# A change to a kernel

A Trainium2 kernel in Tile. Each change is traced through the code before it is run; then its result is given, and at the end why.

## The inputs

From the reference program:

~~~python
D_MODEL = 1024
BATCH = 1
SEQ = 256
DEPTH = 2
N_MIXERS = 2
N_MLSTM = (DEPTH + 1) // 2
N_HGRN = DEPTH // 2
CHUNK = 64
M_HEADS = 8
M_DV = D_MODEL // M_HEADS
M_DQK = M_DV // 2
M_QK = M_HEADS * M_DQK
M_V = M_HEADS * M_DV
M_PROJ = 2 * M_QK + 2 * M_V + 2 * M_HEADS
CONV_K = 4
IGATE_CAP = 15.0
HG_EXPAND = 128
HG_HEADS = D_MODEL // HG_EXPAND
HG_DK = HG_EXPAND
HG_DV = D_MODEL // HG_HEADS
HG_PROJ = 2 * HG_HEADS * HG_DK + 2 * D_MODEL
D_FF = 2816
N_EXPERTS = 8
TOP_K = 2
D_FF_EXPERT = D_FF // 2
EPS = 1e-6
NEG = -1e30
F_FLOOR = 1e-30
DEPTH_2 = 1
MEM_LEN = 256
MOBA_HEADS = 8
MOBA_HEAD_DIM = 64
MOBA_BLOCK = 256
MOBA_TOPK = 3
FOX_HEADS = 8
FOX_HEAD_DIM = 64
MEM_HEADS = 4
MEM_HEAD_DIM = 128
Q_BLOCK = 128
ROPE_THETA = 500000.0
ROPE_FRACTION_DIV = 4
N_BRANCHES = 3
D_FF_2 = ((-((-8 * D_MODEL) // 3)) + 255) // 256 * 256
NORM_EPS = 1e-6
MOBA_WIDTH = MOBA_HEADS * MOBA_HEAD_DIM
FOX_WIDTH = FOX_HEADS * FOX_HEAD_DIM
MEM_WIDTH = MEM_HEADS * MEM_HEAD_DIM
def setup_inputs(seed=0):
    out = dict(first_inputs(seed))
    for name, value in second_inputs(seed + 1).items():
        if name != "x":
            out[name + "_2"] = value
    return out
def setup_inputs(seed=0):
    import zlib
    import numpy as np
    out = dict(_drawn_inputs(seed))
    spreads = {}
    factors = {'norm1_w': 3.685,
     'norm2_w': 2.859,
     'm_i_bias': 8.0,
     'm_conv_b': 8.0,
     'm_norm_w': 6.537,
     'h_norm_w': 4.588,
     'g_q_moba_2': 4.199,
     'g_k_moba_2': 5.651,
     'g_q_fox_2': 4.697,
     'g_k_fox_2': 4.615,
     'g_q_mem_2': 8.0,
     'g_k_mem_2': 8.0,
     'g_mem_2': 5.847,
     'b_forget_2': 32.272}
    for name, (base, spread) in spreads.items():
        noise = np.random.default_rng([zlib.crc32(name.encode()), seed]).standard_normal(out[name].shape)
        drawn = base * np.exp(spread * noise) if base else spread * noise
        out[name] = jnp.asarray(drawn.astype(out[name].dtype))
    for name, factor in factors.items():
        out[name] = (out[name] * factor).astype(out[name].dtype)
    return out
~~~

## The kernel

This version passes the check below. Parts that the changes do not touch are left out, as marked.

~~~python
from collections import deque
from contextlib import ExitStack, contextmanager
from functools import partial
import numpy as np
import concourse.bacc as bacc
import concourse.bass as bass
import concourse.tile as tile
from concourse import mybir
from concourse.bass_utils import run_bass_kernel_spmd
F32 = mybir.dt.float32
F32R = mybir.dt.float32r
BF16 = mybir.dt.bfloat16
I32 = mybir.dt.int32
U32 = mybir.dt.uint32
AF = mybir.ActivationFunctionType
ALU = mybir.AluOpType
AX = mybir.AxisListType
P = 128
S = 256
D = 1024
DC = D // P
EPS = 1e-6
WHOLE = {0, 1, 2, 12}
FF = 2816
NE = 8
FFE = 1408
BIG = 1e30
TINY = 2.0 ** -60
def _cols(v):
    v = np.asarray(v).reshape(-1, P)
    return np.ascontiguousarray(v.T)
def _padcol(v):
    out = np.zeros((P, 1), np.float32)
    out[: v.shape[0], 0] = v
    return out
def _constants():
# ... lines 37 to 52 left out
    for n in range(7):
        L = 1 << n
# ... lines 55 to 76 left out
_CST, _CSTOFF = _constants()
def _vectors(i):
    parts = {
# ... lines 80 to 94 left out
        "gq_fox": _cols(np.tile(i["g_q_fox_2"][0], 2)),
        "gk_fox": _cols(np.tile(i["g_k_fox_2"][0], 2)),
# ... lines 97 to 106 left out
    return np.ascontiguousarray(np.concatenate(list(parts.values()), axis=1)), off
def _by_chunk(w):
    return np.ascontiguousarray(np.asarray(w).reshape(DC, P, -1).transpose(1, 0, 2).reshape(P, -1))
def _gate_weights(w):
    out = np.zeros((D, 40), np.float32)
    out[:, 0:8] = w[:, 3072:3080]
    out[:, 32:40] = w[:, 3080:3088]
    return _by_chunk(out)
def _transposed(x):
    return np.ascontiguousarray(np.asarray(x).reshape(S, DC, P).transpose(2, 1, 0).reshape(P, DC * S))
class Kernel:
    def __init__(self, ctx, tc, a, voff, out, tap=None):
# ... lines 119 to 121 left out
        pool = lambda name, **k: ctx.enter_context(tc.tile_pool(name=name, bufs=1, **k))
# ... lines 123 to 129 left out
        self.tiles, self.wide = 0, False
# ... lines 131 to 133 left out
    def t(self, pool, shape, tag, bufs=1, dt=F32):
        self.uid += 1
        return pool.tile(shape, dt, tag=tag, name=f"{tag}_{self.uid}", bufs=bufs)
    def bank(self, tag="ps"):
        return self.t(self.pp, [P, 512], tag, 4)
    def mm(self, out, l, r, start):
        self.last_mm = self.nc.tensor.matmul(out, l, r, start=start, stop=True, skip_group_check=True).ins
    def mm3(self, out, l, r, start):
        self.mm(out, l[0], r[0], start)
        if len(l) == 1:
            return
        self.mm(out, l[0], r[1], False)
        self.mm(out, l[1], r[0], False)
    def act(self, out, in_, f, **k):
        return self.nc.scalar.activation(out, in_, f, **k)
    def stt(self, out, in0, scalar, in1, op0, op1):
        return self.nc.vector.scalar_tensor_tensor(out, in0=in0, scalar=scalar, in1=in1, op0=op0, op1=op1)
    def tt(self, out, a, b, op):
        return self.nc.vector.tensor_tensor(out, a, b, op=op)
    def ts(self, out, a, s1, op0, s2=None, op1=None):
        if op1 is None:
            self.nc.vector.tensor_scalar(out, a, s1, None, op0=op0)
        else:
            self.nc.vector.tensor_scalar(out, a, s1, s2, op0=op0, op1=op1)
    def split(self, hi, lo, src):
        return self.act(hi, src, AF.Copy), self.tt(lo, src, hi.bitcast(F32), ALU.subtract)
    def raw(self, src, tag="raw"):
        t = self.t(self.wp, list(src.shape), tag, self.raws[tag])
        self.last_dma = self.nc.sync.dma_start(t, src).ins
        return t
    def tiles_t(self, w, c0, n=512, nk=DC):
        wv = w.rearrange("(k p) n -> p k n", p=P)
        return [wv[:, k0 : k0 + 4, c0 : c0 + n] for k0 in range(0, nk, 4)]
# ... lines 167 to 169 left out
        def ffn(wg, wu, wd, n):
            late = []
            for c0 in range(0, n, 512):
                m = min(512, n - c0)
                yield from t(wg, c0, m) + t(wu, c0, m) + late
                wv = wd.rearrange("(f p) n -> p f n", p=P)
                late = [wv[:, f : min(f + 2, (c0 + m) // P), :] for f in range(c0 // P, (c0 + m) // P, 2)]
            yield from late
        def columns(name, *starts):
            for c0 in starts:
                yield from t(a[name], c0)
# ... lines 181 to 195 left out
    def load(self):
        src = next(self.plan, None)
        if src is not None:
            self.tiles += 1
            self.loaded.append(self.raw(src, "raw2" if self.wide and self.tiles % 3 == 0 else "raw"))
        return src is not None
    def prepare(self, n):
        while len(self.ready) < n and (self.loaded or self.load()):
            self.ready.append(self.parts(self.loaded.popleft()))
    def weights(self, ahead=True):
        self.prepare(1)
        hl = self.ready.popleft()
        if ahead:
            self.prepare(self.depth)
        return hl
    @contextmanager
    def behind(self, *instructions):
        with ExitStack() as es:
            for ins in instructions:
                es.enter_context(self.tc.issue_after(ins))
            yield
    def parts(self, raw):
        self.taken += 1
        if self.taken - 1 in WHOLE:
            return (raw,)
        first = self.hold.pop() if self.hold else ()
        return self.parts_of(raw, first if isinstance(first, tuple) and first else (first, first))
    def parts_of(self, raw, behind):
        shape = list(raw.shape)
        hi = self.t(self.wp, shape, "whi", 3, F32R)
        lo = self.t(self.wp, shape, "wlo", 3, F32R)
        n = shape[1]
        step = max(1, n // 2)
        for k, first in zip(range(0, n, step), behind):
            with self.behind(*first):
                self.split(hi[:, k : k + step, :], lo[:, k : k + step, :], raw[:, k : k + step, :])
        return hi, lo
    def cst(self, name):
        g, o, n = _CSTOFF[name]
        return self.csts[g][:, o : o + n]
    def load_cst(self, pool, g):
        src = self.a[f"cst_{g}"]
        self.csts[g] = self.t(pool, list(src.shape), f"cst_{g}")
        self.nc.scalar.dma_start(self.csts[g], src)
    def vec(self, name, lo=0, n=None):
        o, w = self.voff[name]
        return self.vect[:, o + lo : o + lo + (n or w - lo)]
# ... lines 243 to 255 left out
    def like(self, hl, act, k):
        return [x[:, k, :] for x in act] if len(hl) == 2 else (self.full[:, k, :],)
    def proj_t(self, act, n=512, nk=DC, between=None, ends=None):
        nb = n // P
        banks = [self.bank("acc").rearrange("p (a s) -> p a s", a=2) for _ in range((nb + 1) // 2)]
# ... lines 261 to 263 left out
            def product(k, cb):
                return (
                    banks[cb // 2][:, cb % 2, :],
                    [x[:, k, cb * P : (cb + 1) * P] for x in hl],
                    self.like(hl, act, k0 + k),
                    k0 + k == 0 and cb % 2 == 0,
                )
# ... lines 271 to 280 left out
        return banks
    def proj_tok(self, act, between=None):
        banks = [self.bank("acc") for _ in range(2)]
        for k0 in (0, 4):
            hl = self.weights()
            for k in range(4):
                for tt in range(2):
                    self.mm3(
                        banks[tt],
                        [x[:, tt * P : (tt + 1) * P] for x in self.like(hl, act, k0 + k)],
                        [x[:, k, :] for x in hl],
                        k0 + k == 0,
                    )
                if between:
                    between(0.25)
        return banks
# ... lines 297 to 310 left out
    def mean_rsqrt(self, pool, sums, n, tag):
        v = self.t(pool, list(sums.shape), tag + "v", 2)
        self.ts(v, sums, 1.0 / n, ALU.mult, EPS, ALU.add)
        return self.rsqrt(pool, v, tag)
    def spread(self, out, col, start):
        self.mm(out, col.to_broadcast([P, P]), self.cst("ident"), start)
    def token_sums(self, out, sq, start, by=None):
        by = self.cst("ones")[:, 0:1] if by is None else by
        for tt in range(2):
            self.mm(out[:, tt, :], sq[:, tt * P : (tt + 1) * P], by, start and tt == 0)
    def stat_begin(self, tag="ps", second=None, together=6):
        self.second, self.together = second, together
        self.stbank = self.bank(tag)
        self.st = self.stbank[:, 0 : 2 if second is None else 4].rearrange("p (a b) -> p a b", a=2)
        self.stn = 0
    def stat_add(self, chunk, c=0):
        self.square(chunk, c)()
    def square(self, chunk, c=0):
        n, self.stn = self.stn, self.stn + 1
        together, by = (self.together, None) if self.second is None else (1, self.second[:, c, :])
        sq = self.t(self.tp, [P, S], "sq", 4)
        self.act(sq, chunk, AF.Square)
        if n < together:
            if n > 0:
                self.last_add = self.nc.gpsimd.tensor_tensor(sq, self.squares, sq, op=ALU.add).ins
            self.squares = sq
            if n < together - 1:
                return lambda: None
        return lambda: self.token_sums(self.st, sq, n == together - 1, by)
    def stat_end(self, busy=False):
        r = self.stat_tokens()
        if busy:
            self.idle_products(5)
        ps = self.stat_spread(r)
        if busy:
            with self.behind(self.last_mm):
                self.idle_products(3)
        return ps
    def idle_products(self, n):
        for _ in range(n):
            self.mm(self.stbank[:, S:], self.cst("ident"), self.x[:, 0, :], True)
    def stat_tokens(self):
        n = 1 if self.second is None else 2
        v = self.t(self.tp, [P, 2, n], f"st{n}v", 2)
        self.ts(v[:, :, 0], self.st[:, :, 0], 1.0 / D, ALU.mult, EPS, ALU.add)
        if n == 2:
            self.ts(v[:, :, 1], v[:, :, 0], EPS, ALU.mult)
            self.stt(v[:, :, 1], self.st[:, :, 1], 1.0 / D, v[:, :, 1], ALU.mult, ALU.add)
        return self.rsqrt(self.tp, v, f"st{n}")
    def stat_spread(self, r):
        n = r.shape[2]
        ps = self.bank()[:, : n * S].rearrange("p (a s) -> p a s", a=n)
        for i in reversed(range(n)):
            for tt in range(2):
                self.spread(ps[:, i, tt * P : (tt + 1) * P], r[:, tt, i : i + 1], i == n - 1 and tt == 0)
        return ps[:, 0, :] if n == 1 else ps
    def act_tiles(self):
        return [self.t(self.cp, [P, DC, S], "act_hi", 1, F32R), self.t(self.cp, [P, DC, S], "act_lo", 1, F32R)]
# ... lines 369 to 386 left out
    def scaled(self, x, g, tiles=None):
        hi, lo = tiles or self.act_tiles()
        for c in range(DC):
            self.act(hi[:, c, :], x[:, c, :], AF.Copy, scale=g[:, c : c + 1])
            last = self.stt(lo[:, c, :], x[:, c, :], g[:, c : c + 1], hi[:, c, :].bitcast(F32), ALU.mult, ALU.subtract)
        self.last_normed = [last.ins]
        self.hold = [] if tiles else [[last.ins]] * 3
        return hi, lo
    def held_factor(self, ps):
        r = self.t(self.rest, [P, S], "factor")
        self.act(r, ps, AF.Copy)
        return r
    def ada_tile(self, layer, j, tag="raw2"):
        w = self.t(self.wp, [P, 2, D], tag, self.raws[tag])
        self.nc.sync.dma_start(w, self.a["ada_w"][layer, 2 * j : 2 * j + 2].rearrange("c p k -> p c k"))
        o = layer * 48 + 2 * j
        with self.behind(*self.ada_behind):
            for i in range(2):
                last = self.nc.vector.scalar_tensor_tensor(
                    w[:, i, :], in0=w[:, i, :], scalar=1.0, in1=self.cond, op0=ALU.mult, op1=ALU.mult,
                    accum_out=self.mod[:, o + i : o + i + 1],
                )
            self.tt(self.mod[:, o : o + 2], self.mod[:, o : o + 2], self.vec("ada_b", o, 2), ALU.add)
        return last.ins
    def ada_until(self, n):
        while self.ada_now < n:
            self.ada_tile(self.ada_now // 24, self.ada_now % 24)
            self.ada_now += 1
    def ada_step(self, amount):
        self.ada_owed += amount
        while self.ada_owed >= 1:
            self.ada_owed -= 1
            self.ada_until(min(self.ada_now + 1, 48))
# ... lines 420 to 424 left out
        def normed(chunks):
            for c in chunks:
                t = self.t(self.tp, [P, S], "sq", 4)
                self.stt(t, x[:, c, :], g[:, c : c + 1], r, ALU.mult, ALU.mult)
                self.act(self.full[:, c, :], t, AF.Identity, bias=shift[:, c : c + 1])
        for j in range(4):
            self.ada_tile(0, j, "raw2" if j % 2 else "raw")
            last = self.ada_tile(0, 4 + j, "raw")
# ... lines 433 to 448 left out
    def mod_part(self, layer, i):
        o = layer * 48 + i * 8
        return self.mod[:, o : o + 8]
    def gain(self, layer, i, w):
        g = self.t(self.cp, [P, 8], f"gain{layer}{i}", 1)
        self.stt(g, self.mod_part(layer, i), 1.0, w, ALU.add, ALU.mult)
        return g
    def resid(self, ps, c, gate):
        chunk = self.x[:, c, :]
        if gate is None:
            resid = self.tt(chunk, ps, chunk, ALU.add)
        else:
            resid = self.stt(chunk, ps, gate[:, c : c + 1], chunk, ALU.mult, ALU.add)
        self.last_resid = resid.ins
        return self.square(chunk)
    def out_proj(self, act, gate, between=None, also=None):
        self.stat_begin()
        self.depth = 2
        def chunk(ps, c):
            sums = self.resid(ps, c, gate)
            def products():
                if also:
                    also(c)
                sums()
            return products
        for g in range(2):
            self.proj_t(act, between=between, ends=lambda banks, cb: chunk(banks[cb // 2][:, cb % 2, :], 4 * g + cb))
    def ffn(self, act, gate=None, between=None, factor=None):
# ... lines 477 to 484 left out
                def product(j, cb):
                    return (
                        down[0][cb // 2][:, cb % 2, :],
                        [x[:, j, cb * P : (cb + 1) * P] for x in hl],
                        hs[i + j],
                        first and i + j == 0 and cb % 2 == 0,
                    )
# ... lines 492 to 505 left out
        with self.tc.tile_pool(name="ffn", bufs=1) as pool:
# ... lines 507 to 549 left out
    def conditions(self, pool):
        self.cond = self.t(pool, [P, D], "cond")
        for half in range(2):
            ps = self.bank()
            for i in range(4):
                self.spread(ps[:, i * P : (i + 1) * P], self.vec("c", half * 4 + i, 1), i == 0)
            self.act(self.cond[:, half * 512 : (half + 1) * 512], ps, AF.Silu)
    def load_small(self, pool, name, plain=False):
        src = self.a[name]
        n = src.shape[1] // DC
        w = self.t(pool, [P, DC * n], name)
        self.nc.scalar.dma_start(w, src)
        if plain:
            return (w.rearrange("p (k n) -> p k n", k=DC),)
        hl = [self.t(pool, [P, DC, n], name + x, 1, F32R) for x in "hl"]
        with self.behind(*self.last_normed):
            self.split(*[x.rearrange("p k n -> p (k n)") for x in hl], w)
        return hl
    def small(self, out, hl, act):
        for k in range(DC):
            self.mm3(out, [x[:, k, :] for x in hl], self.like(hl, act, k), k == 0)
    def head_norm(self, pool, banks, heads, dst, scale, gain=None, by=None):
        nc = self.nc
        hd = 512 // heads
        ss = self.t(pool, [P, 2, heads], f"ss{heads}", 2)
        for tt in range(2):
            sq = self.t(self.tp, [P, 512], "sg", 2)
            square = self.act(sq, banks[tt], AF.Square, scale=1.0 if by is None else by[:, tt, :])
            total = nc.vector.tensor_reduce(ss[:, tt, :], sq.rearrange("p (h d) -> p h d", h=heads), axis=AX.X, op=ALU.add)
        self.last_squares = square.ins, total.ins
        r = self.mean_rsqrt(pool, ss, hd, f"r{heads}")
        if by is not None:
            self.tt(r, r, by.to_broadcast([P, 2, heads]), ALU.mult)
        for tt in range(2):
            y = self.t(self.tp, [P, 512], "h", 2)
            yv = y.rearrange("p (h d) -> p h d", h=heads)
            self.tt(yv, banks[tt].rearrange("p (h d) -> p h d", h=heads), r[:, tt, :].unsqueeze(2).to_broadcast([P, heads, hd]), ALU.mult)
            if gain is not None:
                self.tt(yv, yv, gain.unsqueeze(1).to_broadcast([P, heads, hd]), ALU.mult)
                tab = lambda n: self.cst(n)[:, tt * 8 : tt * 8 + 8].unsqueeze(1).to_broadcast([P, heads, 8])
                a, b, c, d = (self.t(pool, [P, heads, 8], n) for n in ("ra", "rb", "rc", "rd"))
                x1, x2 = yv[:, :, 0:8], yv[:, :, 8:16]
# ... lines 592 to 598 left out
            for c in range(4):
                nc.tensor.transpose(ps[:, c * P : (c + 1) * P], y[:, c * P : (c + 1) * P], self.cst("ident"))
            self.act(dst[:, :, tt * P : (tt + 1) * P], ps.rearrange("p (c t) -> p c t", c=4), AF.Copy, scale=scale)
    def run(self):
        nc, a, tc = self.nc, self.a, self.tc
# ... lines 604 to 606 left out
        with tc.tile_pool(name="cond", bufs=1) as pool:
# ... lines 608 to 612 left out
            with tc.tile_pool(name="mlstm", bufs=1) as mlstm:
# ... lines 614 to 630 left out
            with tc.tile_pool(name="hgrn", bufs=1) as hgrn:
                act = self.normed(x, self.stat_end(True), self.gain(1, 1, self.vec("n1", 8, 8)), self.mod_part(1, 0))
                act = self.hgrn(hgrn, act)
            self.ada_until(48)
        self.wide = False
        with tc.tile_pool(name="moe", bufs=1) as pool:
            kv = self.ctx.enter_context(tc.tile_pool(name="memkv", bufs=1, side="right"))
            self.mk = self.t(kv, [P, 4, S], "mk")
            self.mv = self.t(kv, [P, 2, 512], "mv")
            self.route_begin(pool)
            mem = self.memory_norm(pool)
            self.out_proj(act, self.mod_part(1, 2), also=self.route_add)
            self.tap("x3", x)
            self.moe(pool, mem)
        self.wide = False
        self.tap("x4", x)
        self.rest = self.ctx.enter_context(tc.tile_pool(name="rest", bufs=1, side="right"))
        g = self.t(self.rest, [P, 8], "gmix")
        self.tt(g, self.vec("final"), self.vec("g_mix"), ALU.mult)
        act = self.scaled(x, g)
        by = self.t(self.rest, [P, 2, 2], "by")
        nc.vector.tensor_copy(by, self.stat_tokens())
        self.attention(act, by)
        self.tap("x5", x)
        act = self.scaled(x, self.vec("g_ffn"))
        with self.behind(*self.last_normed):
            r = self.stat_tokens()
        down = self.ffn(act, factor=lambda: self.held_factor(self.stat_spread(r)))
        ov = self.out.rearrange("p (c s) -> p c s", c=DC)
        for b in range(4):
            self.tt(x[:, 2 * b : 2 * b + 2, :], down[b], x[:, 2 * b : 2 * b + 2, :], ALU.add)
            nc.sync.dma_start(ov[:, 2 * b : 2 * b + 2, :], x[:, 2 * b : 2 * b + 2, :])
    def memory_norm(self, pool):
        m = self.raw(self.a["memT"].rearrange("p (c s) -> p c s", c=DC))
        self.stat_begin()
        for c in range(DC):
            self.stat_add(m[:, c, :])
        tiles = [self.t(pool, [P, DC, S], n, 1, F32R) for n in ("yeh", "yel")]
        return self.scaled(m, self.vec("g_mem"), tiles), self.stat_tokens()
    def memory(self, pool, act, by):
        keys = self.proj_tok(act)
        products = self.last_mm
        self.head_norm(pool, keys, 4, self.mk, self.vec("gk_mem"), by=by)
        E = mybir.EngineType
        for engine, last in zip((E.PE, E.SP, E.Activation, E.DVE), (products, self.last_dma) + self.last_squares):
            with self.behind(last):
                self.tc.mark_branch_hint_location("overflow", "LikelyTaken", [engine])
        for tt, bank in enumerate(self.proj_tok(act)):
            self.act(self.mv[:, tt, :], bank, AF.Copy, scale=by[:, tt, :])
    def log_sigmoid(self, pool, f, tag):
        e = self.t(pool, [8, S], tag + "e")
        out = self.t(pool, [8, S], tag + "o")
        self.stt(e, f, -1.0, f, ALU.mult, ALU.max)
        self.act(e, e, AF.Exp, scale=-1.0)
        self.act(e, e, AF.Ln, bias=self.one[:8, 0:1])
        self.stt(out, f, 0.0, e, ALU.min, ALU.subtract)
        return out
    def two_rows(self, pool, rows, tag):
        both = self.t(pool, [P, S], tag, 1, F32R)
        self.nc.gpsimd.memset(both.bitcast(F32), 0.0)
        self.act(both[0:8, :], rows, AF.Copy)
        self.tt(both[32:40, :], rows, both[0:8, :].bitcast(F32), ALU.subtract)
        return both
    def row(self, out, both, h, start):
        self.mm(out, self.pick[:, h : h + 1].to_broadcast([P, P]), both, start)
    def running_sum(self, out, in_):
        n = in_.shape[0]
        self.nc.vector.tensor_tensor_scan(out, self.one[:n, :], in_, 0.0, op0=ALU.mult, op1=ALU.add)
    def mlstm(self, pool, act):
        nc, a = self.nc, self.a
        self.load_cst(pool, "mlstm")
        gate_w = self.load_small(pool, "gate_w", True)
        q = self.t(pool, [P, 4, S], "q")
        k = self.t(pool, [P, 4, S], "k")
        v = self.t(pool, [P, 2, D], "v")
        so = self.t(pool, [P, DC, S], "so")
        num = self.t(pool, [P, DC, S], "num")
        work = deque()
        def step(f):
            self.ada_step(f * 1.1)
            if work:
                work.popleft()()
        def convolved(g, dst):
            for b, bank in enumerate(self.proj_t(act, between=step if g else None)):
                for j in range(2):
                    cb = g * 4 + b * 2 + j
                    y = self.t(pool, [P, S], "conv", 2)
                    src = bank[:, j, :]
                    tap = lambda n: self.vec("conv_w", n * 8 + cb, 1)
                    self.act(y, src, AF.Identity, scale=tap(3), bias=self.vec("conv_b", cb, 1))
                    for n in range(3):
                        d = 3 - n
                        self.stt(y[:, d:], src[:, : S - d], tap(n), y[:, d:], ALU.mult, ALU.add)
                    self.act(dst[:, b * 2 + j, :], y, AF.Silu)
# ... lines 725 to 728 left out
        li, fp, bsum, u, mrun, floor = (row(n) for n in ("li", "fp", "bsum", "u", "mrun", "floor"))
        self.ts(li, gp[0:8, :S], self.vec("i_bias")[:8, :], ALU.add)
        nc.vector.tensor_copy(fp, gp[32:40, :S])
        self.ts(fp, fp, self.vec("f_bias")[:8, :], ALU.add)
        self.act(li, li, AF.Tanh, scale=1.0 / 15.0)
        lf = self.log_sigmoid(pool, fp, "lf")
        self.running_sum(bsum, lf)
        self.stt(u, li, 15.0, bsum, ALU.mult, ALU.subtract)
        nc.vector.tensor_tensor_scan(mrun, u, u, 0.0, op0=ALU.max, op1=ALU.max)
        self.tt(floor, bsum, mrun, ALU.add)
        self.act(floor, floor, AF.Exp, scale=-1.0)
        cols = self.t(pool, [P, 2, 2, 8], "cols")
        cps = self.bank()
        for n, src in enumerate((u, floor)):
            for sc in range(2):
                o = n * 16 + sc * 8
                nc.tensor.transpose(cps[:, o : o + 8], src[:, sc * P : (sc + 1) * P], self.cst("ident")[:8, :8])
        nc.vector.tensor_copy(cols.rearrange("p a b c -> p (a b c)"), cps[:, :32])
        low = self.cst("low")
        decay = []
        mrows = self.two_rows(pool, mrun, "mrows")
        def decay_of(h):
            pm = self.bank()
            self.row(pm[:, :S], mrows, h, True)
            e = self.t(pool, [P, 384], "e", 8)
            self.stt(e[:, 0:S], pm[:, :S], cols[:, 0, 0, h : h + 1], low, ALU.subtract, ALU.max)
            self.stt(e[:, S:384], pm[:, P:S], cols[:, 0, 1, h : h + 1], low[:, :P], ALU.subtract, ALU.max)
            self.act(e, e, AF.Exp, scale=-1.0)
            decay.append(e)
        work.extend(partial(decay_of, h) for h in range(8))
        convolved(1, k)
        probs = []
        def scores_of(c):
            pair = [(self.bank(), q[o : o + 64, c, :], k[o : o + 64, c, :]) for o in (0, 64)]
            for ps, qh, kh in pair:
                self.mm(ps[:, 0:S], kh[:, 0:P], qh, True)
            for ps, qh, kh in pair:
                self.mm(ps[:, S : S + P], kh[:, P:S], qh[:, P:S], False)
            for ps, qh, kh in pair:
                p = decay[len(probs)]
                self.stt(p, ps[:, :384], 0.125, p, ALU.mult, ALU.mult)
                probs.append(p)
        for c in range(4):
            work.extend(([lambda: None] * 3 if c == 0 else [lambda: None]) + [partial(scores_of, c)])
        for g in range(2):
            for tt, bank in enumerate(self.proj_tok(act, between=step)):
                self.act(v[:, tt, g * 512 : (g + 1) * 512], bank, AF.Copy)
        sums = self.bank()[:, :32].rearrange("p (n a h) -> p n a h", n=2, a=2)
        def values_of(h):
            p = probs[h]
            pn = self.bank()
            vh = v[:, :, h * P : (h + 1) * P]
            self.mm(pn[:, :S], vh[:, 0, :], p[:, :S], True)
            self.mm(pn[:, P:S], vh[:, 1, :], p[:, S:384], False)
            self.token_sums(sums[:, 0, :, h : h + 1], p[:, :S], h == 0)
            self.mm(sums[:, 0, 1, h : h + 1], p[:, S:384], self.cst("ones")[:, 0:1], False)
            sq = self.t(self.tp, [P, S], "sq", 4)
            self.act(sq, pn[:, :S], AF.Square)
            self.token_sums(sums[:, 1, :, h : h + 1], sq, False)
            self.last_num = self.act(num[:, h, :], pn[:, :S], AF.Copy, scale=self.vec("m_norm", h, 1)).ins
        work.extend(partial(values_of, h) for h in range(8))
        def gates(g):
            banks = self.proj_t(act, between=step)
            with self.tc.issue_after(self.last_num):
                for b, bank in enumerate(banks):
                    self.act(so[:, g * 4 + b * 2 : g * 4 + b * 2 + 2, :], bank, AF.Sigmoid)
# ... lines 795 to 815 left out
    def lower_bounds(self):
        self.lb, gam, inv, self.oml = (self.t(self.cp, [P, 8], n) for n in ("lb", "gam", "inv", "oml"))
        self.tt(gam, self.vec("lb"), self.vec("lb"), ALU.subtract)
        self.act(gam, gam, AF.Exp)
        self.nc.vector.reciprocal(inv, gam)
        self.tt(gam, gam, inv, ALU.mult)
        self.tt(self.lb, gam, gam, ALU.subtract)
        self.ts(self.oml, self.lb, -1.0, ALU.mult, 1.0, ALU.add)
    def hgrn(self, pool, act):
# ... lines 825 to 855 left out
        def queries(between=None):
            q = self.t(pool, [P, 4, S], "q", 2)
            for b, bank in enumerate(self.proj_t(act, between=between)):
                self.act(q[:, 2 * b : 2 * b + 2, :], bank, AF.Silu)
            return q
        def scores(q, k, bc, at, cr):
# ... lines 862 to 869 left out
            for n in range(8):
                L = 1 << n
# ... lines 872 to 928 left out
        def tiles():
            return self.t(pool, [P, 4, 2, P], "aT", 2), self.t(pool, [P, 4, P], "cross")
# ... lines 931 to 933 left out
        def step(amount):
            self.ada_step(amount)
            owed[0] += 2.25 * amount
            while owed[0] >= 1 and todo:
                owed[0] -= 1
                if next(todo[0], "end") == "end":
                    todo.popleft()
# ... lines 941 to 943 left out
        for g in range(2):
            for tt, bank in enumerate(self.proj_tok(act, between=step)):
                self.act(v[:, tt, g * 512 : (g + 1) * 512], bank, AF.Copy)
        hi, lo = self.act_tiles()
        y = outputs(0, *ac[0])
        for g in range(2):
            banks = self.proj_t(act, between=step)
            while todo:
                step(1)
            for b, bank in enumerate(banks):
                sl, to = slice(2 * b, 2 * b + 2), slice(4 * g + 2 * b, 4 * g + 2 * b + 2)
                sg = self.t(pool, [P, 2, S], "sgate", 2)
# ... lines 956 to 962 left out
    def route_begin(self, pool):
        nc = self.nc
        g, shift = self.gain(1, 4, self.vec("n2", 8, 8)), self.mod_part(1, 3)
        both = self.t(pool, [P, 4, 512], "late_w").rearrange("p a b -> p (a b)")
        self.gdiag = both[:, :D].rearrange("p (c n) -> p c n", c=DC)
        self.srow = both[:, D:]
        self.gw = self.t(self.cp, [P, DC, 8], "gw")
        nc.gpsimd.tensor_tensor(self.gw, self.router_w, g.unsqueeze(2).to_broadcast([P, DC, 8]), op=ALU.mult)
        for c in range(DC):
            nc.gpsimd.tensor_tensor(self.gdiag[:, c, :], self.cst("ident"), g[:, c : c + 1].to_broadcast([P, P]), op=ALU.mult)
        for half in range(2):
            ps = self.bank()
            for i in range(4):
                self.spread(ps[:, i * P : (i + 1) * P], shift[:, 4 * half + i : 4 * half + i + 1], i == 0)
            self.act(self.srow[:, half * 512 : half * 512 + 512], ps, AF.Copy)
        ps = self.bank()
        self.lgp = ps[:, :16].rearrange("p (a e) -> p a e", a=2)
        for c in range(DC):
            self.mm(ps[:, 16:24], shift[:, c : c + 1].to_broadcast([P, P]), self.router_w[:, c, :], c == 0)
        self.sw = self.t(self.cp, [P, 8], "sw")
        self.act(self.sw, ps[:, 16:24], AF.Copy)
    def route_add(self, c):
        for tt in range(2):
            self.mm(self.lgp[:, tt, :], self.x[:, c, tt * P : (tt + 1) * P], self.gw[:, c, :], False)
    def moe(self, pool, mem):
        nc, a, tc = self.nc, self.a, self.tc
        lg = self.t(pool, [P, 2, 8], "lg")
        xps = []
        for half in range(2):
            for tt in range(2):
                ps = self.bank("acc" if half else "ps")
                for c in range(4):
                    cc = half * 4 + c
# ... lines 996 to 998 left out
        for tt in range(2):
            self.stt(lg[:, tt, :], self.lgp[:, tt, :], r[:, tt, :], self.sw, ALU.mult, ALU.add)
        xt = [self.t(pool, [P, 2, D], n, 1, F32R) for n in ("xth", "xtl")]
        sm = lambda tag, shape=(P, 2, 8): self.t(pool, list(shape), tag)
        bcast = lambda x: x.unsqueeze(2).to_broadcast([P, 2, 8])
        desc = self.cst("desc").unsqueeze(1).to_broadcast([P, 2, 8])
        eq, oh1, oh2, l2 = (sm(n) for n in ("eq", "oh1", "oh2", "l2"))
        m1, m2, mx = (sm(n, (P, 2)) for n in ("m1", "m2", "mx"))
        def first_max(l, m, oh):
            nc.vector.tensor_reduce(m, l, axis=AX.X, op=ALU.max)
            self.tt(eq, l, bcast(m), ALU.is_ge)
            self.tt(eq, eq, desc, ALU.mult)
            nc.vector.tensor_reduce(mx, eq, axis=AX.X, op=ALU.max)
            self.tt(oh, eq, bcast(mx), ALU.is_equal)
        first_max(lg, m1, oh1)
        self.stt(l2, oh1, -3e38, lg, ALU.mult, ALU.add)
        first_max(l2, m2, oh2)
        mask, gate, pos, tmp = (sm(n) for n in ("mask", "gate", "pos", "tmp"))
        routed = self.tt(mask, oh1, oh2, ALU.add).ins
        pps = self.bank()
        self.mm(pps[:, 0:8], self.cst("before"), mask[:, 0, :], True)
        self.mm(pps[:, 8:16], self.cst("before"), mask[:, 1, :], False)
        self.mm(pps[:, 8:16], self.cst("ones"), mask[:, 0, :], False)
        self.mm(pps[:, 16:24], self.cst("ones"), mask[:, 0, :], False)
        self.mm(pps[:, 16:24], self.cst("ones"), mask[:, 1, :], False)
        nc.vector.tensor_copy(pos.rearrange("p a b -> p (a b)"), pps[:, :16])
        most = sm("most", (P, 1))
        mosti = self.t(pool, [P, 1], "mosti", 1, I32)
        nc.vector.tensor_reduce(most, pps[:, 16:24], axis=AX.X, op=ALU.max)
        nc.vector.tensor_copy(mosti, most)
        for n, ps in enumerate(xps):
            half, tt = n // 2, n % 2
            sl = slice(half * 512, half * 512 + 512)
            t = self.t(self.tp, [P, 512], "h", 2)
            self.stt(t, ps, r[:, tt, :], self.srow[:, sl], ALU.mult, ALU.add)
            self.split(xt[0][:, tt, sl], xt[1][:, tt, sl], t)
        e2, w1, w2 = (sm(n, (P, 2)) for n in ("e2", "w1", "w2"))
        self.tt(e2, m2, m1, ALU.subtract)
        self.act(e2, e2, AF.Exp)
        self.ts(w1, e2, 1.0, ALU.add)
        nc.vector.reciprocal(w1, w1)
        self.tt(w2, w1, e2, ALU.mult)
        self.tt(gate, oh1, bcast(w1), ALU.mult)
        self.tt(tmp, oh2, bcast(w2), ALU.mult)
        self.tt(gate, gate, tmp, ALU.add)
        self.wide = True
        self.hold = [[routed], []]
        self.memory(pool, *mem)
        self.depth = 1
        while len(self.loaded) < 2:
            self.load()
        over = nc.values_load(mosti[0:1, 0:1], min_val=0, max_val=S)
        self.hold = []
        with tc.If(over > P, label="overflow"):
            late = self.t(pool, [P, 2, 8], "late")
            self.ts(late, pos, float(P), ALU.subtract)
            self.experts(pool, xt, late, mask, gate, True)
        self.experts(pool, xt, pos, mask, gate, False)
    def experts(self, pool, xt, pos, mask, gate, late):
        nc, a = self.nc, self.a
        g2 = self.mod_part(1, 5)
        def load(src):
            if not late:
                return self.weights()
            w = self.t(pool, [P, 4, 512], "late_w")
            w = w.rearrange("p a b -> p (a b)")[:, : src.shape[1] * src.shape[2]].rearrange("p (a b) -> p a b", a=src.shape[1])
            nc.sync.dma_start(w, src)
            return (w,)
        def product(out, x, w, start):
            if not late:
                self.mm3(out, x, w, start)
            else:
                self.mm(out, x[0].bitcast(F32), w[0], start)
                self.mm(out, x[1].bitcast(F32), w[0], False)
        for pr in range(NE // 2):
            disp = self.t(pool, [P, 2, 2, P], "disp", 2, F32R)
            for i in range(2):
                e = 2 * pr + i
                for tt in range(2):
                    self.ts(disp[:, tt, i, :], self.cst("iota"), pos[:, tt, e : e + 1], ALU.is_equal, mask[:, tt, e : e + 1], ALU.mult)
            xe = self.act_tiles()
            for c in range(DC):
                ps = self.bank()
                for n in range(2):
                    for tt in range(2):
                        self.mm(ps[:, n * S : (n + 1) * S], xt[n][:, tt, c * P : (c + 1) * P], disp[:, tt, :, :].rearrange("p e s -> p (e s)"), n + tt == 0)
                self.act(xe[0][:, c, :], ps[:, :S], AF.Copy)
                self.act(xe[1][:, c, :], ps[:, S:], AF.Copy)
            gps = self.bank()
            gslot = self.t(pool, [P, 2], "gslot", 2)
            for i in range(2):
                e = 2 * pr + i
                for tt in range(2):
                    self.mm(gps[:, i : i + 1], disp[:, tt, i, :].bitcast(F32), gate[:, tt, e : e + 1], i + tt == 0)
            nc.vector.tensor_copy(gslot, gps[:, :2])
            back = self.t(pool, [P, 2, S], "back", 1, F32R)
            bps = self.bank()
            for i in range(2):
                for tt in range(2):
                    self.mm(bps[:, i * S + tt * P : i * S + (tt + 1) * P], disp[:, tt, i, :], self.identr, i + tt == 0)
            self.act(back.rearrange("p a s -> p (a s)"), bps, AF.Copy)
            ye = [self.t(pool, [P, 2, D], n, 1, F32R) for n in ("yeh", "yel")]
            for i in range(2):
                e = 2 * pr + i
                wg = a["moe_w_gate"][e].rearrange("(k p) n -> p k n", p=P)
                wu = a["moe_w_up"][e].rearrange("(k p) n -> p k n", p=P)
                wd = a["moe_w_down"][e].rearrange("(f p) n -> p f n", p=P)
                yb = []
                def turned(h, n):
                    hps = self.bank()
                    for f in range(n // P):
                        nc.tensor.transpose(hps[:, f * P : (f + 1) * P], h[:, f * P : (f + 1) * P], self.cst("ident"))
                    ht = [self.t(pool, [P, 512], m, 2, F32R) for m in ("hth", "htl")]
                    self.split(ht[0][:, :n], ht[1][:, :n], hps[:, :n])
                    return ht
                def down(ht, c0, n):
                    nf = n // P
                    if not yb:
                        yb.extend([self.bank(), self.bank()])
                    for f0 in range(0, nf, 2):
                        m = min(2, nf - f0)
                        fc = c0 // P + f0
                        hl = load(wd[:, fc : fc + m, :])
                        for f in range(m):
                            sl = slice((f0 + f) * P, (f0 + f + 1) * P)
                            for half in range(2):
                                product(yb[half], [x[:, sl] for x in ht], [x[:, f, half * 512 : half * 512 + 512] for x in hl], fc + f == 0)
                pend = None
                for c0 in range(0, FFE, 512):
                    n = min(512, FFE - c0)
                    bk = []
                    for wv in (wg, wu):
                        ps = self.bank("acc")
                        for k0 in (0, 4):
                            hl = load(wv[:, k0 : k0 + 4, c0 : c0 + n])
                            for k in range(4):
                                product(ps[:, :n], [x[:, k0 + k, i * P : (i + 1) * P] for x in xe], [x[:, k, :] for x in hl], k0 + k == 0)
                        bk.append(ps)
                        if wv is wg and pend is not None:
                            pend = (turned(pend[0], pend[2]),) + pend[1:]
                    sg = self.t(self.tp, [P, 512], "sg", 2)
                    h = self.t(self.tp, [P, 512], "h", 2)
                    self.act(sg[:, :n], bk[0][:, :n], AF.Silu)
                    self.tt(h[:, :n], sg[:, :n], bk[1][:, :n], ALU.mult)
                    if c0 + n == FFE:
                        h = turned(h, n)
                    if pend is not None:
                        down(*pend)
                    pend = (h, c0, n)
                down(*pend)
                for half in range(2):
                    hs = slice(half * 512, half * 512 + 512)
                    self.act(ye[0][:, i, hs], yb[half], AF.Copy, scale=gslot[:, i : i + 1])
                    self.stt(ye[1][:, i, hs], yb[half], gslot[:, i : i + 1], ye[0][:, i, hs].bitcast(F32), ALU.mult, ALU.subtract)
            last = not late and pr == NE // 2 - 1
            if last:
                second = self.t(self.cp, [P, DC, 2], "second")
                nc.vector.tensor_copy(second[:, :, 0], self.one[:, :DC])
                self.tt(second[:, :, 1], self.vec("final"), self.vec("final"), ALU.mult)
                self.stat_begin("acc", second)
            for c2 in range(4):
                ps = self.bank()
                for j in range(2):
                    c = 2 * c2 + j
                    for i in range(2):
                        for n in range(2):
                            self.mm(ps[:, j * S : (j + 1) * S], ye[n][:, i, c * P : (c + 1) * P], back[:, i, :], i + n + j == 0)
                    self.stt(self.x[:, c, :], ps[:, j * S : (j + 1) * S], g2[:, c : c + 1], self.x[:, c, :], ALU.mult, ALU.add)
                    if last:
                        self.stat_add(self.x[:, c, :], c)
    def causal_heads(self, pool, q, k, v, y, bias):
        nc = self.nc
        queries = (slice(0, P), slice(P, 384))
        for c in range(4):
# ... lines 1173 to 1175 left out
            for ps, qh, kh in pair:
                self.mm(ps[:, P:384], qh[:, P:S], kh, False)
            if bias is not None:
                for i, (ps, qh, kh) in enumerate(pair):
                    self.row(ps[:, 0:P], bias[:, 0:P], 2 * c + i, False)
                    self.row(ps[:, P:384], bias, 2 * c + i, False)
            for ps, qh, kh in pair:
                self.mm(ps[:, 0:P], self.identb, self.upb, False)
                self.mm(ps[:, S:384], self.identb, self.upb, False)
            probs = []
            for ps, qh, kh in pair:
                nm, sm = (self.t(pool, [P, 2], n, 2) for n in ("nm", "sm"))
                e = self.t(pool, [P, 384], "e", 2)
                for j, sl in enumerate(queries):
                    nc.vector.tensor_reduce(nm[:, j : j + 1], ps[:, sl], axis=AX.X, op=ALU.max, negate=True)
                    last = self.act(e[:, sl], ps[:, sl], AF.Exp, bias=nm[:, j : j + 1], accum_out=sm[:, j : j + 1])
                nc.vector.reciprocal(sm, sm)
                for j, sl in enumerate(queries):
                    self.ts(e[:, sl], e[:, sl], sm[:, j : j + 1], ALU.mult)
                pt = self.bank()
                for j in range(3):
                    nc.tensor.transpose(pt[:, j * P : (j + 1) * P], e[:, j * P : (j + 1) * P], self.cst("ident"))
                p = self.t(pool, [P, 384], "p", 2)
                nc.vector.tensor_copy(p, pt[:, :384])
                probs.append(p)
            po = self.bank()
            heads = [(po[i * 64 : i * 64 + 64], v[:, :, (2 * c + i) * 64 : (2 * c + i + 1) * 64], p) for i, p in enumerate(probs)]
            for out, vh, p in heads:
                self.mm(out[:, :S], vh[:, 0, :], p[:, :S], True)
            for out, vh, p in heads:
                self.mm(out[:, P:S], vh[:, 1, :], p[:, S:384], False)
            self.split(y[0][:, c, :], y[1][:, c, :], po[:, :S])
        return last
    def attention(self, act, both):
        nc, a = self.nc, self.a
        with ExitStack() as es:
            pool = es.enter_context(self.tc.tile_pool(name="attn", bufs=1))
            self.load_cst(pool, "attn")
            self.identb = self.t(pool, [P, P], "identb", 1, BF16)
            nc.vector.tensor_copy(self.identb, self.cst("ident"))
            self.upb = self.t(pool, [P, P], "upb", 1, BF16)
            nc.vector.tensor_copy(self.upb, self.cst("up"))
            merged = self.t(pool, [P, DC, S], "merged")
            flat = lambda x: x.rearrange("p a s -> p (a s)")
            by = both[:, :, 1:2]
            def qk(heads, tag, scale, gain=None, banks=None):
                out = self.t(pool, [P, 4, S], tag, 2)
                self.head_norm(pool, banks or self.proj_tok(act), heads, out, scale, gain, by)
                return out
            def scaled(gain, scale):
                g = self.t(pool, [P, 1], "scaled" + gain)
                self.ts(g, self.vec(gain), scale, ALU.mult)
                return g
            def values():
                v = self.t(self.wp, [P, 2, 512], "raw2", self.raws["raw2"])
                for tt, bank in enumerate(self.proj_tok(act)):
                    self.act(v[:, tt, :], bank, AF.Copy, scale=by[:, tt, :])
                return v
            def gates(last):
                sa = self.t(pool, [P, DC, S], "sa")
                for g in range(2):
                    for b, bank in enumerate(self.proj_t(act)):
                        c = g * 4 + 2 * b
                        self.tt(sa[:, c : c + 2, :], bank, r.unsqueeze(1).to_broadcast([P, 2, S]), ALU.mult)
                with self.tc.issue_after(last.ins):
                    for c in range(0, DC, 2):
                        self.act(sa[:, c : c + 2, :], sa[:, c : c + 2, :], AF.Sigmoid)
                return sa
# ... lines 1244 to 1257 left out
            def outputs():
                return [self.t(pool, [P, 4, S], n, 1, F32R) for n in ("yh", "yl")]
# ... lines 1260 to 1314 left out
_WEIGHTS = (
# ... lines 1316 to 1319 left out
def arrays_of(inputs):
    i = {k: np.asarray(v) for k, v in inputs.items()}
    vecs, voff = _vectors(i)
    arrays = {"vecs": vecs, "xT": _transposed(i["x"][0]), "memT": _transposed(i["mem_2"][0])}
    arrays["gate_w"] = _gate_weights(i["m_w_in"][0])
    arrays["router_w"] = _by_chunk(i["moe_router"][0])
    arrays["forget_w"] = _by_chunk(i["w_in_2"][0][:, 3072:3080])
    arrays.update(_CST)
    arrays["ada_w"] = np.ascontiguousarray(i["ada_w"].transpose(0, 2, 1).reshape(2, 6 * DC, P, D))
    for n in _WEIGHTS:
        arrays[n] = np.ascontiguousarray(i[n][0])
    return arrays, voff
def kernel(**inputs):
    arrays, voff = arrays_of(inputs)
    nc = bacc.Bacc("TRN2", target_bir_lowering=False, num_devices=1)
    aps = {}
    for n, v in arrays.items():
        aps[n] = nc.dram_tensor(f"in_{n}_dram", v.shape, mybir.dt.from_np(v.dtype), kind="ExternalInput").ap()
    out = nc.dram_tensor("out_0_dram", (P, DC * S), F32, kind="ExternalOutput").ap()
    with tile.TileContext(nc) as tc, ExitStack() as ctx:
        Kernel(ctx, tc, aps, voff, out).run()
    r = run_bass_kernel_spmd(nc, [{f"in_{n}_dram": v for n, v in arrays.items()}], core_ids=[0])
    o = np.asarray(r.results[0]["out_0_dram"]).reshape(P, DC, S)
    return np.ascontiguousarray(o.transpose(2, 1, 0).reshape(1, S, D))
~~~

## The check

Each version is built for the chip and then run in the instruction-level simulator with its race detector on. The run must end, and the outputs must be finite and agree with the reference within bounds. A version can fail by a data race, a semaphore race, a deadlock, NaN or inf, wrong values, a read of memory that it has not written, or a refusal by the build. The simulator fills memory that was never written with NaN and refuses most reads of bytes that still belong to an earlier tile. Tile gives a tile its slot at its first write; tiles of one tag take their slots in the order in which the code first writes them, while other ready work may be reordered; a deadlock over slots is found when the kernel is built.

## Change 1, to the kernel above

~~~diff
--- before.py
+++ after.py
@@ -675,8 +675,11 @@
         for engine, last in zip((E.PE, E.SP, E.Activation, E.DVE), (products, self.last_dma) + self.last_squares):
             with self.behind(last):
                 self.tc.mark_branch_hint_location("overflow", "LikelyTaken", [engine])
-        for tt, bank in enumerate(self.proj_tok(act)):
-            self.act(self.mv[:, tt, :], bank, AF.Copy, scale=by[:, tt, :])
+        banks = self.proj_tok(act)
+        def values():
+            for tt, bank in enumerate(banks):
+                self.act(self.mv[:, tt, :], bank, AF.Copy, scale=by[:, tt, :])
+        return values
     def log_sigmoid(self, pool, f, tag):
         e = self.t(pool, [8, S], tag + "e")
         out = self.t(pool, [8, S], tag + "o")
@@ -1043,7 +1046,8 @@
         self.tt(gate, gate, tmp, ALU.add)
         self.wide = True
         self.hold = [[routed], []]
-        self.memory(pool, *mem)
+        disp = self.dispatch(pool, pos, mask, 0, "disp0")
+        values = self.memory(pool, *mem)
         self.depth = 1
         while len(self.loaded) < 2:
             self.load()
@@ -1053,8 +1057,16 @@
             late = self.t(pool, [P, 2, 8], "late")
             self.ts(late, pos, float(P), ALU.subtract)
             self.experts(pool, xt, late, mask, gate, True)
-        self.experts(pool, xt, pos, mask, gate, False)
-    def experts(self, pool, xt, pos, mask, gate, late):
+        values()
+        self.experts(pool, xt, pos, mask, gate, False, disp)
+    def dispatch(self, pool, pos, mask, pr, tag="disp"):
+        disp = self.t(pool, [P, 2, 2, P], tag, 2 if tag == "disp" else 1, F32R)
+        for i in range(2):
+            e = 2 * pr + i
+            for tt in range(2):
+                self.ts(disp[:, tt, i, :], self.cst("iota"), pos[:, tt, e : e + 1], ALU.is_equal, mask[:, tt, e : e + 1], ALU.mult)
+        return disp
+    def experts(self, pool, xt, pos, mask, gate, late, disp=None):
         nc, a = self.nc, self.a
         g2 = self.mod_part(1, 5)
         def load(src):
@@ -1070,12 +1082,10 @@
             else:
                 self.mm(out, x[0].bitcast(F32), w[0], start)
                 self.mm(out, x[1].bitcast(F32), w[0], False)
+        both = [self.bank("acc") for _ in range(2)] if late else None
         for pr in range(NE // 2):
-            disp = self.t(pool, [P, 2, 2, P], "disp", 2, F32R)
-            for i in range(2):
-                e = 2 * pr + i
-                for tt in range(2):
-                    self.ts(disp[:, tt, i, :], self.cst("iota"), pos[:, tt, e : e + 1], ALU.is_equal, mask[:, tt, e : e + 1], ALU.mult)
+            if pr or disp is None:
+                disp = self.dispatch(pool, pos, mask, pr)
             xe = self.act_tiles()
             for c in range(DC):
                 ps = self.bank()
@@ -1128,7 +1138,7 @@
                     n = min(512, FFE - c0)
                     bk = []
                     for wv in (wg, wu):
-                        ps = self.bank("acc")
+                        ps = both[len(bk)] if late else self.bank("acc")
                         for k0 in (0, 4):
                             hl = load(wv[:, k0 : k0 + 4, c0 : c0 + n])
                             for k in range(4):
~~~

### Trace

1. Hunks in order.
- `memory`: the value projection `proj_tok(act)` stays in place. Its two ScalarE evacuations into `self.mv` move into a closure `values`. Touches two "acc" PSUM banks and `by`.
- `moe`, before the If: a new `dispatch(..., 0, "disp0")` makes a one-slot SBUF tile [128,2,2,128] F32R.
- `moe`, after the If: `values()` is called, and `disp` is passed to the ordinary `experts`.
- `dispatch`: the old loop as a method; tag "disp" keeps 2 slots.
- `experts`: on the late path two "acc" banks, `both`, are taken once; the dispatch is skipped for pr=0 when one is given.
- Gate/up products: the late path uses `both[len(bk)]` instead of a new "acc" bank.

2. The "acc" slots. `bank` gives each tag 4 slots of [128,512] fp32, one 2 KiB bank each; "ps" and "acc" together fill the 8 banks.
- `xps` for half=1 takes two, read by the `stt` in the `enumerate(xps)` loop before the If.
- `keys` takes two, read in `head_norm` (Square, then the `tt` into `yv`), also before the If.
- The value banks V0 and V1 take the slots `xps` frees. Their last reader is now after the If, so both are held across it.
- Inside the If, `both` needs two more: 2 + 2 = 4, equal to the slot count.
Does the late path take any other "acc" bank? `turned`, `yb`, `gps`, `bps` and the scatter use `self.bank()`, tag "ps". `stat_begin("acc", second)` sits under `last = not late and ...`. The count stops at four, so no cycle arises there.

3. Reuse of `both`. FFE=1408 gives c0 = 0, 512, 1024 with n = 512, 512, 384.
- c0=0: `len(bk)` is 0 for wg, so both[0]; after `bk.append(ps)` it is 1 for wu, so both[1]. `start` is `k0 + k == 0`, and in the late `product` only the first `mm` carries it.
- c0=512: `bk = []` resets, and the gate matmuls rewrite both[0]. Has the previous content been read? `act(sg, bk[0], Silu)` and `tt(h, sg, bk[1], mult)` for c0=0 precede them in the code, on the same tile, so Tile records the write-after-read.
- c0=1024: 384 columns are written and `[:, :n]` is read; stale columns 384..511 stay unread.
- `pend` holds `h`, an SBUF tile, not a bank.
The Trainium skill, "PSUM — Partial Sum Buffer", states that a first matmul clears the written bits of its whole bank; here each group owns its bank. All 8 experts × 3 chunks repeat this pattern with the same result.

4. Do V0 and V1 survive the If? No late matmul names them, and steps 2 and 3 put late products only in other slots. Their bits matter only to matmuls; the ScalarE copy reads data. If `over > P` is false, `both` is never written at run time and V0, V1 sit unchanged. After the If, `values()` precedes `experts(..., False)`, whose first two `bank("acc")` take the free slots; c0=512 needs two more, available once the copies finish. The copies read only V0, V1 and `by`.

5. The `by` tile, whose read has moved. `memory_norm` returns `self.stat_tokens()`, which ends in `self.rsqrt(self.tp, v, f"st{n}")` with n=1, tag stem "st1". `rsqrt` is left out, so its slot count cannot be read. `by` was already live across one later "st1" result: `memory_norm` runs before `out_proj`, and the `r` used in `moe` comes from left-out lines after it. Does the longer life cross a further "st1" allocation? The late `experts` calls no `stat_tokens`, and `head_norm` uses stem "r4" in `pool`. The next printed call is in `run` after `moe`, with n=2. The set of tiles live beside `by` in that tag is unchanged.

6. `self.mv` is allocated in `run` from "memkv" with one slot. Its first write moves after the If, outside any conditional, so it runs on both paths. Its readers are in `attention`, partly left out, which is called after `moe` returns. Nothing printed between the old and new position reads `mv`.

7. `disp0`. It reads `pos` (written by `tensor_copy(pos..., pps[:, :16])`) and `mask` (written by `routed = self.tt(mask, oh1, oh2, add)`), both earlier in `moe`, and `cst("iota")`. For pr=0, e = 0 and 1, tt = 0 and 1: four VectorE `tensor_scalar` writes cover all of [128,2,2,128]. Both pointer scalars are fp32 at partition 0, sharing a dtype as the Trainium skill, "DVE: scalar operands, raw-bit mode, write accounting and state across instructions", requires. Its neighbours on VectorE are `tt(gate, gate, tmp)` before and the splits of `memory` after; `self.hold` is consumed only in `parts`, so `dispatch` leaves it alone.

8. Which dispatch does each path use?
- Late: `disp` is None, so pr=0 builds from the `pos` parameter, which is `late = pos - 128`; pr=1..3 likewise.
- Ordinary: pr=0 is falsy and `disp` is given, so `disp0` from true `pos`; pr=1, 2, 3 build "disp" tiles.
Could the late path overwrite `disp0`? It uses tag "disp", a different slot, and the rebinding of `disp` is local to the call. `pos` and `mask` are only read in the If. Values match the original on both paths.

9. Space. `disp0` adds 2·2·128·4 = 2048 bytes a partition to "moe". "disp" still needs its two slots. The total cannot be formed, since `self.raws` and other pools are left out.

10. Slot hand-over at the If boundary. The If is scheduled as a unit. `both[0]` is first written after the late gather, and needs the `keys` slots, whose readers in `head_norm` are all before the If and depend on nothing later. Tiles living across the If existed already in SBUF (`xt`, `gate`, loaded weights); a PSUM tile doing so is new, and the Trainium skill does not say anything about it. The removed block held only the two copies, with no manual wait.

11. Weighing. No printed line produces a fault. The riskiest new access is the late path's "acc" use while V0 and V1 hold half the tag; it is closed by `both = [self.bank("acc") for _ in range(2)] if late else None`, which limits the If to exactly the two free slots. What remains open is 2 KiB of SBUF growth against an unformed total, then the builder's handling of PSUM tiles held across the If. The forecast is a pass.

Verdict before the run: it passes the check (chance of passing: 77 in 100).

### Result

The version passed the check.

## Why change 1 passed

A near version deadlocked:

~~~text
DeadlockException: Deadlock detected!
Tile disp_726_5649 (needed by I-5646, BassTileConditionalBlock from kernel.py::1056) is waiting for a slot of tag 'disp' of pool 'moe' (bufs=2); only 1 of that tag's slots is held (by disp_692_5441), but this control-flow block can't start until as many are free as its body uses.
Tile raw_1186_8196 (needed by I-8197, InstDMACopy from kernel.py::162) is waiting for a slot of tag 'raw' of pool 'weights' (bufs=4); all of that tag's slots are held by raw_1160_8075, raw_1169_8120, raw_1176_8150, raw_724_5630.
[cut]
~~~

From that version to this one:

~~~diff
--- before.py
+++ after.py
@@ -1047,5 +1047,5 @@
         self.wide = True
         self.hold = [[routed], []]
-        disp = self.dispatch(pool, pos, mask, 0)
+        disp = self.dispatch(pool, pos, mask, 0, "disp0")
         values = self.memory(pool, *mem)
         self.depth = 1
@@ -1060,6 +1060,6 @@
         values()
         self.experts(pool, xt, pos, mask, gate, False, disp)
-    def dispatch(self, pool, pos, mask, pr):
-        disp = self.t(pool, [P, 2, 2, P], "disp", 2, F32R)
+    def dispatch(self, pool, pos, mask, pr, tag="disp"):
+        disp = self.t(pool, [P, 2, 2, P], tag, 2 if tag == "disp" else 1, F32R)
         for i in range(2):
             e = 2 * pr + i
@@ -1083,4 +1083,5 @@
                 self.mm(out, x[0].bitcast(F32), w[0], start)
                 self.mm(out, x[1].bitcast(F32), w[0], False)
+        both = [self.bank("acc") for _ in range(2)] if late else None
         for pr in range(NE // 2):
             if pr or disp is None:
@@ -1138,5 +1139,5 @@
                     bk = []
                     for wv in (wg, wu):
-                        ps = self.bank("acc")
+                        ps = both[len(bk)] if late else self.bank("acc")
                         for k0 in (0, 4):
                             hl = load(wv[:, k0 : k0 + 4, c0 : c0 + n])
~~~

The deciding rule comes from the near version's message: a control-flow block cannot start until as many slots of a tag as its body uses are free or already held by tiles that the body uses. A tile that the body does not use and that is held across `tc.If(over > P)` must therefore leave enough slots of its tag for the body.

The near version built the early dispatch under tag "disp" (bufs=2). `disp_692_5441` held one slot until the ordinary `experts` call after the If. The late body allocates "disp" for pr=0..3 and cycles both slots, so I-5646 waited for a slot that is freed only after it. The waiting `raw` tile is likely a consequence. Here `self.dispatch(pool, pos, mask, 0, "disp0")` with `2 if tag == "disp" else 1` gives the held tile its own slot and leaves both "disp" slots free.

The same rule applies to "acc" (4 slots). The two value banks now live until `values()`. The late body formerly allocated 8 × 3 × 2 = 48 "acc" tiles; `both = [self.bank("acc") for _ in range(2)] if late else None` cuts that to two, and 2 + 2 = 4. The near version lacked this line too, but the printed part of the message, which is cut, does not name "acc"; no version missing only `both` is shown, so the need for that line is inferred from the rule. The deadlock was found at build, so it produced no program. The pass settles nothing about the chip.

The trace in hindsight. Steps 2 and 11 counted the two held "acc" banks against the two taken by `both`. Steps 8 and 9 noted that `disp0` has a separate tag, but treated it as a matter of overwriting and space. The trace never identified it as the line that keeps both "disp" slots free for the If, which is the deadlock the near version shows. Steps 5 and 6 rested on left-out lines (`rsqrt`, the `r` of `moe`, `attention`); step 9 could not form a total. The pass settles, for the build and simulator, the 2048 extra bytes a partition and PSUM tiles held across the If.

To carry over. When a change makes a tile that the body does not use live across a Tile `If` block, count for that tile's tag the slots that such tiles hold across the block plus the slots the body uses, and compare the sum with `bufs`. Do this for every such tag, in SBUF as well as PSUM.
